# A change to a kernel

A Trainium2 kernel in Tile. Each change is traced through the code before it is run; then its result is given, and at the end why.

## The inputs

From the reference program:

~~~python
D_MODEL = 1024
BATCH = 1
SEQ = 1024
DEPTH = 1
DEC_BATCH = 1
DEC_SEQ = 1024
PAST_LEN = 128
F_WIDTH = D_MODEL
F_GROUPS = 4
F_GROUP_DIM = F_WIDTH // F_GROUPS
H_WIDTH = D_MODEL
H_ORDER = 2
N_DIR = 2
SHORT_CONV = 3
FILT_EMB = 33
FILT_BANDS = (FILT_EMB - 1) // 2
FILT_HIDDEN = 64
N_BRANCH = 2
RMS_EPS = 1e-6
DECAY_TARGET = 1e-2
FAST_DECAY_PCT = 0.3
SLOW_DECAY_PCT = 1.5
PROJ_COLS = 2 * F_WIDTH + (H_ORDER + 1) * H_WIDTH + H_WIDTH + N_BRANCH * D_MODEL
kernel_name = "fourier_hyena_gated_encoder"
_drawn_inputs = setup_inputs
def setup_inputs(seed: int = 0) -> dict:
    key = jax.random.key(seed)
    ks = jax.random.split(key, 20)
    f32 = jnp.float32
    nrm = lambda k, shape, s: jax.random.normal(k, shape, f32) * s
    base_decay = jnp.abs(jnp.linspace(math.log(DECAY_TARGET) / FAST_DECAY_PCT,
                                      math.log(DECAY_TARGET) / SLOW_DECAY_PCT,
                                      H_WIDTH, dtype=f32))
    decay = jnp.broadcast_to(base_decay, (DEPTH, N_DIR, H_ORDER, H_WIDTH))
    decay = decay + nrm(ks[11], (DEPTH, N_DIR, H_ORDER, H_WIDTH), 0.1)
    return {
        "x_prompt": nrm(ks[0], (BATCH, SEQ, D_MODEL), 1.0),
        "x_sample": nrm(ks[1], (DEC_BATCH, DEC_SEQ, D_MODEL), 1.0),
        "g_pre": 1.0 + nrm(ks[2], (DEPTH, D_MODEL), 0.02),
        "w_in": nrm(ks[3], (DEPTH, D_MODEL, PROJ_COLS), D_MODEL ** -0.5),
        "w_short": nrm(ks[4], (DEPTH, SHORT_CONV, 3 * H_WIDTH), SHORT_CONV ** -0.5),
        "filt_w1": nrm(ks[5], (DEPTH, FILT_EMB, FILT_HIDDEN), FILT_EMB ** -0.5),
        "filt_b1": nrm(ks[6], (DEPTH, FILT_HIDDEN), 0.1),
        "filt_freq1": 1.0 + nrm(ks[7], (DEPTH, FILT_HIDDEN), 0.05),
        "filt_w2": nrm(ks[8], (DEPTH, FILT_HIDDEN, FILT_HIDDEN), FILT_HIDDEN ** -0.5),
        "filt_b2": nrm(ks[9], (DEPTH, FILT_HIDDEN), 0.1),
        "filt_freq2": 1.0 + nrm(ks[10], (DEPTH, FILT_HIDDEN), 0.05),
        "filt_w3": nrm(ks[12], (DEPTH, FILT_HIDDEN, N_DIR * H_ORDER * H_WIDTH),
                       FILT_HIDDEN ** -0.5),
        "filt_decay": decay,
        "hyena_d": nrm(ks[13], (DEPTH, H_ORDER, H_WIDTH), 0.1),
        "w_fourier_out": nrm(ks[14], (DEPTH, F_WIDTH, D_MODEL), F_WIDTH ** -0.5),
        "w_hyena_out": nrm(ks[15], (DEPTH, H_WIDTH, D_MODEL), H_WIDTH ** -0.5),
        "b_merge": nrm(ks[16], (DEPTH, N_BRANCH * D_MODEL), 0.01),
        "w_out": nrm(ks[17], (DEPTH, D_MODEL, D_MODEL), D_MODEL ** -0.5),
        "g_post": 1.0 + nrm(ks[18], (DEPTH, D_MODEL), 0.02),
    }
def setup_inputs(seed=0):
    import zlib
    import numpy as np
    out = dict(_drawn_inputs(seed))
    spreads = {}
    factors = {'w_short': 4.295,
     'filt_w1': 6.69,
     'filt_b1': 8.0,
     'filt_freq1': 8.0,
     'filt_w2': 6.327,
     'filt_b2': 8.0,
     'filt_freq2': 8.0,
     'filt_w3': 6.168,
     'filt_decay': 8.0,
     'hyena_d': 3.872,
     'w_hyena_out': 4.272,
     'b_merge': 8.0,
     'g_post': 12.266,
     'w_fourier_out': 3.627}
    for name, (base, spread) in spreads.items():
        noise = np.random.default_rng([zlib.crc32(name.encode()), seed]).standard_normal(out[name].shape)
        drawn = base * np.exp(spread * noise) if base else spread * noise
        out[name] = __import__('jax').numpy.asarray(drawn.astype(out[name].dtype))
    for name, factor in factors.items():
        out[name] = (out[name] * factor).astype(out[name].dtype)
    return out
~~~

## The kernel

This version passes the check below. Parts that the changes do not touch are left out, as marked.

~~~python
import math
import re
from contextlib import ExitStack, contextmanager
import numpy as np
import concourse.bass as bass
import concourse.tile as tile
from concourse import mybir
F32 = mybir.dt.float32
F32R = mybir.dt.float32r
I32 = mybir.dt.int32
AF = mybir.ActivationFunctionType
ALU = mybir.AluOpType
MUL, ADD, SUB = ALU.mult, ALU.add, ALU.subtract
P = 128
# ... lines 15 to 31 left out
def _tables():
# ... lines 33 to 35 left out
    th = np.zeros((P, 8, 6))
    for pi, (f1, hf) in enumerate(PAIRS):
# ... lines 38 to 55 left out
        if f1 in (0, 4):
            th[:, pi] = np.stack([ct, -st, -cm, -st, -ct2, st2], axis=1)
        else:
            th[:, pi] = np.stack([ct, -st, 0 * ct, 0 * ct, st, 0 * ct], axis=1)
# ... lines 60 to 63 left out
    t["c_th"] = th.astype(np.float32)
# ... lines 65 to 76 left out
    t["c_alt"] = ae.astype(np.float32).reshape(P, 2 * 86)
# ... lines 78 to 84 left out
    t["c_chan"] = _hl(np.concatenate([cg, sg, d0], axis=1))
# ... lines 86 to 90 left out
    t["c_chx"] = xs.astype(np.float32).reshape(P, 4 * P)
# ... lines 92 to 112 left out
    t["c_vec"] = v
# ... lines 114 to 131 left out
class K:
    def __init__(self, tc, a, dbg=None):
        self.tc, self.nc, self.a = tc, tc.nc, a
        self.dbg = dbg or {}
        self.behind = None
    def split(self, h, l, src, eng="pool", heng="act"):
        nc = self.nc
        if heng == "act":
            self.rounded = nc.scalar.copy(h, src)
        else:
            nc.vector.tensor_copy(h, src)
        self.left = self.sub(eng, l, src, h)
# ... lines 144 to 156 left out
    def setup(self, ctx):
        tc, nc, a = self.tc, self.nc, self.a
        self.cp = cp = ctx.enter_context(tc.tile_pool(name="cp", bufs=1))
        self.ps = ctx.enter_context(tc.tile_pool(name="ps", bufs=2, space=bass.MemoryType.PSUM))
        self.dr = ctx.enter_context(tc.tile_pool(name="dr", bufs=1, space=bass.MemoryType.DRAM))
        def ld(name, shape, src, eng=nc.sync):
            t = cp.tile(shape, F32, name=name)
            eng.dma_start(t, src)
# ... lines 165 to 167 left out
        self.vec = cp.tile([P, 14], F32, name="vec")
        self.th = cp.tile([P, 48], F32, name="th")
        self.wsh = cp.tile([P, 72], F32, name="wsh")
        self.bm = cp.tile([P, 16], F32, name="bm")
# ... lines 172 to 275 left out
    def norm(self, b, px, pf):
# ... lines 277 to 280 left out
        for m in range(8):
            x = px.tile([P, D], F32, tag="x", name=f"x{b}_{m}", bufs=3)
            with tc.issue_after(self.stored.ins):
# ... lines 284 to 297 left out
                x = px.tile([P, D], F32, tag="x", name=f"x0_{m}", bufs=3)
            self.nc.sync.dma_start(x, self.a["x0"][m * P:(m + 1) * P, :])
            self.xs[m] = x
    ORDER = (
        "sq01D sq00A sq02A sums00D sums01D sq03A norms0 cast00 lows00 sc001D sc002D sc003D cast01 sc000D trans000 "
        "lows01 sq10A sc012A sq11A trans001 sc013D sq12D sc010D evac000 warm1 trans010 evac001 fold000 trans011 "
        "fold001 phd sq13A sums11D sc011A norms1 evac010 evac011 sums10D high00 cast10 warm1 trans020 sc100A "
        "sc101D fold010 warm4 PA001 rest00 trans021 sc102D PA000 lows10 sc103A evac020 fold011 sums21D cast11 PB00 "
        "trans101 sums20D evac021 lows11 trans100 fold020 high01 PA010 fold021 rest01 cast20 evac100 evac101 "
        "high02 lows20 fold100 cast21 lows21 PA011 trans110 fold101 trans111 PB01 evac110 sc113D PA020 trans030 "
        "rest02 evac111 syA sc112D PA021 high10 sc111A fold110 sc110A sums31D trans031 fold111 PA101 PB02 evac030 "
        "trans121 evac031 high11 trans120 rest10 PA100 PB10 sums30D evac120 PA111 rest11 evac121 fold120 cast30 "
        "fold121 fold030 cast31 trans131 high12 PA110 fold031 trans130 evac130 rest12 PB11 evac131 PA120 PA121 "
        "lows30 high03 PB12 fold130 fold131 PA030 high13 lows31 PA131 PA031 PA130 rest03 rest13 PB13 PB03 ")
    def first_half(self, pw, W, fo, px, pf, later):
        nc, tc, a = self.nc, self.tc, self.a
        xs = self.xs = {}
        ss = px.tile([P, 8], F32, tag="ss", name="ss0")
        rs = self.rs = px.tile([P, 8], F32, tag="rs", name="rs0")
        low, root, sq4 = [px.tile([P, 8], F32, name=f"{n}0", bufs=1) for n in ("low", "root", "sqr")]
        fv, we, wo, tp, xg, eo = {}, {}, {}, {}, {}, {}
        pair = lambda t: t.rearrange("p (a b) -> p a b", a=2)
        ks = lambda kp: slice(2 * kp, 2 * kp + 2)
        def load_w(kp, j):
            if kp == 1:
                t = px.tile([P, D], F32, tag=("x", "eo")[j], name=f"wf1{j}", bufs=(3, 2)[j])
                w = t[:, 0:520].rearrange("p (a b c) -> p a b c", a=2, b=2)
            else:
                w = pw.tile([P, 2, 2, 130], F32, tag="wfv", name="wfv", bufs=2)
            fv[kp, j] = w
            k = 2 * kp + j
            nc.sync.dma_start(w.rearrange("p a b c -> p (a b c)"), a["w_fv"][k * P:(k + 1) * P, 0])
        def sums(kp, j, eng):
            if kp not in we:
                we[kp] = px.tile([P, 2, 260], F32, tag="dg", name="wes", bufs=1)
                wo[kp] = pf.tile([P, 2, 256], F32, tag=f"qp{1 - kp % 2}", name="wos", bufs=1)
            w = fv[kp, j]
            self.add(eng, pair(we[kp][:, j]), w[:, :, 0], w[:, :, 1])
            self.sub(eng, pair(wo[kp][:, j]), w[:, :, 0, 0:P], w[:, :, 1, 0:P])
            if kp % 2 == 0:
                load_w(kp // 2 + 2, j)
        def cast(kp, i):
            nc.scalar.copy(W[i][0][:, ks(kp)], (we, wo)[i][kp])
        def lows(kp, i):
            self.sub("dve", W[i][1][:, ks(kp)], (we, wo)[i][kp], W[i][0][:, ks(kp)])
        def square(h, j, eng):
            x, o = xs[self.ROWS[h][j]], ss[:, 4 * h + j:4 * h + j + 1]
            if eng == "act":
                nc.scalar.activation(scrap[0], x, AF.Square, accum_out=o)
            else:
                nc.vector.tensor_tensor_reduce(scrap[1], x, x, 1.0, 0.0, MUL, ADD, o)
        def norms(h):
            q = slice(4 * h, 4 * h + 4)
            nc.scalar.activation(root[:, q], ss[:, q], AF.Sqrt, bias=eps, scale=1.0 / D)
            nc.vector.tensor_scalar(low[:, q], ss[:, q], -0.5 / D, -0.5 * RMS_EPS, op0=MUL, op1=ADD)
            nc.vector.reciprocal(rs[:, q], root[:, q])
            self.mul("dve", sq4[:, q], rs[:, q], rs[:, q])
            self.mul("dve", sq4[:, q], sq4[:, q], low[:, q])
            self.stt("dve", rs[:, q], sq4[:, q], 1.5, rs[:, q], ADD, MUL)
        def scale(h, n, j, eng):
            x, r = xs[self.ROWS[h][j]][:, 512 * n:512 * n + 512], rs[:, 4 * h + j:4 * h + j + 1]
            if eng == "dve":
                nc.vector.tensor_scalar(x, x, r, None, op0=MUL)
            else:
                nc.scalar.mul(x, x, r)
        def trans(h, kp, j):
            k = 2 * kp + j
            t = tp[h, kp, j] = self.psum("T", 2, "tpx")
            for q, m in enumerate(sorted(self.ROWS[h])):
                nc.tensor.transpose(t[:, q * P:(q + 1) * P], xs[m][:, k * P:(k + 1) * P], self.ident)
        def evac(h, kp, j):
            if j == 0:
                xg[h, kp] = px.tile([P, 2, 514], F32, tag="xg", name=f"xg0_{h}{kp}", bufs=2)
                self.cleared = nc.gpsimd.memset(xg[h, kp][:, :, 512 + h:514], 0.0)
                if h:
                    nc.scalar.copy(xg[h, kp][:, :, 512:513], fo["r6"][:, ks(kp)].unsqueeze(2))
            t, k = xg[h, kp], 2 * kp + j
            nc.scalar.activation(t[:, j, 0:512], tp[h, kp, j], AF.Copy, scale=self.gpre[:, k:k + 1])
            d = self.d_x[0][k].rearrange("p (a b) -> p a b", b=256)
            self.stored = nc.sync.dma_start(d[:, 1:3] if h else d[:, 0::3], t[:, j, 0:512].rearrange("p (a b) -> p a b", a=2))
# ... lines 378 to 387 stand in the diff
                eo[h, kp] = px.tile([P, 2, 2, 2, P], F32, tag="eo", name="eo", bufs=2)
            fw = t[:, :, 0:256].rearrange("p k (a r) -> p k r a", r=2)
            bw = t[:, :, 512:256:-1].rearrange("p k (a r) -> p k r a", r=2)
            (self.sub if e else self.add)("dve", eo[h, kp][:, :, e], fw, bw)
        def part(n, h, kp):
            t = fo[("eh", "el")[n]][:, ks(kp), :, :, P * h:P * h + P]
            return t.rearrange("p k e r a -> p (k e r) a")
        def high(h, kp):
            nc.scalar.copy(part(0, h, kp), eo[h, kp].rearrange("p k e r a -> p (k e r) a"))
        def rest(h, kp):
            self.left = self.sub("dve", part(1, h, kp), eo[h, kp].rearrange("p k e r a -> p (k e r) a"), part(0, h, kp))
        at = lambda i, k, e, m: fo[("eh", "el")[i]][:, k, e, m // 2, P * (m % 2):P * (m % 2) + P]
        def first(h, kp, e):
            for k in (2 * kp, 2 * kp + 1):
                for m in (h, 2 + h):
                    for i in range(2):
                        self.mm(p[e, m], at(0, k, e, m), W[e][i][:, k], k + i == 0 and (e == 0 or m == h), False, e == 1)
        def last(h, kp):
            for e in range(2):
                for k in (2 * kp, 2 * kp + 1):
                    for m in (h, 2 + h):
                        self.mm(p[e, m], at(1, k, e, m), W[e][0][:, k], False, k == 7, e == 1)
        def sumsof(h):
            for m in (h, 2 + h):
                if (0, m) not in p:
                    p[0, m] = self.psum("mm", 4, "pfv0")[:, 0:260]
            t = self.psum("X", 2, "pfv1")
            for i in range(2):
                p[1, 2 * i + h] = t[:, 256 * i:256 * i + 256]
        def warm(n):
            for i in range(n):
# ... lines 419 to 424 stand in the diff
        self.load_rows(1, px, pf)
        layer = self.layer = self.hidden(0, px, pf)
        next(layer)
        for j in range(2):
            load_w(1, j)
        scrap = [fo[t][:, 7].rearrange("p a b c -> p (a b c)") for t in ("eh", "el")]
        p = {}
        idle = self.psum("X", 2, "warm")
        warm(WARM)
        sumsof(0)
        idle = p[0, 1] = self.psum("mm", 4, "pfv0")[:, 0:260]
        acts = {"sq": square, "norms": norms, "sc": scale, "sums": sums, "cast": cast, "lows": lows, "trans": trans,
                "evac": evac, "fold": fold, "high": high, "rest": rest, "PA": first, "PB": last, "warm": warm}
        engines = {"A": "act", "D": "dve", "P": "pool"}
        with self.in_order():
            nc.scalar.activation(root[:, 0:1], self.ones[:, 0:1], AF.Sqrt)
            for name, at_, eng in re.findall(r"([A-Za-z]+?)(\d*)([ADP]?)(?:\s|$)", self.ORDER):
                if name in ("phd", "sy"):
                    next(layer)
                    continue
                at_ = [int(at_)] if name == "warm" else [int(d) for d in at_]
                if name == "PA" and at_[0] and (1, 1) not in p:
                    sumsof(1)
                acts[name](*at_, *([engines[eng]] if eng else []))
            self.opened = self.left
            r5 = fo["r5"].unsqueeze(2).to_broadcast([P, 8, 2])
            self.split(fo["x5"][:, :, 0:33:32], fo["x5"][:, :, 2:35:32], r5, "dve", "act")
            made = self.operands(pf)
# ... lines 453 to 461 stand in the diff
        xt = px.tile([P, 8, P], F32, tag="x", name=f"xk{b}_{k}", bufs=3)
        loaded = nc.sync.dma_start(xt.rearrange("p m c -> p (m c)"), a["x1c"][k])
        xg = px.tile([P, L + 2], F32, tag="xg", name=f"xg{b}_{k}", bufs=2)
        nc.gpsimd.memset(xg[:, L:L + 2], 0.0)
        for n in range(2):
            tp = self.psum("mm", 4, "tpx")
            for q in range(4):
                m = 4 * n + q
                self.mm(tp[:, q * P:(q + 1) * P], xt[:, m], self.diag[:, m], True, True)
            s = slice(512 * n, 512 * n + 512)
            nc.scalar.activation(xg[:, s], tp, AF.Copy, scale=self.gpre[:, k:k + 1])
            nc.sync.dma_start(self.d_x[b][k][:, s], xg[:, s])
        eo = px.tile([P, 2, 2, 256], F32, tag="eo", name="eo", bufs=2)
        fw = xg[:, 0:512].rearrange("p (a r) -> p r a", r=2)
        bw = xg[:, 1024:512:-1].rearrange("p (a r) -> p r a", r=2)
        self.add("dve", eo[:, 0], fw, bw)
        self.sub("dve", eo[:, 1], fw, bw)
        self.split(fo["eh"][:, k], fo["el"][:, k], eo, "dve", "act")
        x5 = fo["x5"][:, k]
        hi = x5[:, b:b + 33:32]
# ... lines 482 to 500 stand in the diff
        return self.mm(out, L_[1], R_[0], False, stop)
    def pfv(self, p, e, m, k, W, fo):
        r, c0 = m // 2, P * (m % 2)
        self.mm3(p[:, :(260, 256)[e]], (fo["eh"][:, k, e, r, c0:c0 + P], fo["el"][:, k, e, r, c0:c0 + P]),
                 (W[e][0][:, k], W[e][1][:, k]), k == 0, k == 7)
    def operands(self, pf):
        return [[pf.tile([P, 4, n], F32R, tag=f"{t}{i}", name=f"{t}{i}", bufs=1) for i in range(2)]
                for t, n in (("ee", 260), ("oo", 256))]
    def keep(self, made, e, m, p):
        h, l = made[e]
        self.split(h[:, m], l[:, m], p[:, :(260, 256)[e]], "dve", "act")
    def fourier_half(self, b, half, W, fo, px, pf, made=None, begun={}):
        nc = self.nc
        WE, WO = W
        def pair(shape, tag, bufs=1):
            return [pf.tile(shape, F32R, tag=f"{tag}{i}", name=f"{tag}{i}", bufs=bufs) for i in range(2)]
        kept = (0, 2) if made else ()
        made = made or self.operands(pf)
        EE, OO = made
        for e in range(2):
            for m in range(4):
                p = begun.get((e, m))
                if p is None and m not in kept:
                    p = self.psum("mm", 4, f"pfv{e}")
                    for k in range(8):
                        self.pfv(p, e, m, k, W, fo)
                if m not in kept:
                    self.keep(made, e, m, p)
                if e == (b + half == 0):
                    if m == 0:
                        p5 = self.psum("mm", 4, "pfx")[0:36, :260]
                    for k in (2 * m, 2 * m + 1):
                        for i in range(2):
                            self.mm(p5, fo["x5"][:, k], WE[i][:, k], k + i == 0, k + i == 8)
        X5, XX, PX = fo["x5t"], fo["xx"], fo["px"]
        nc.scalar.copy(X5[0:36], p5)
        self.sub("dve", X5[32:36], p5[32:36], X5[32:36])
        EX = fo["ex"]
        for i in range(2):
            for g in range(2):
# ... lines 541 to 546 stand in the diff
            pe = self.psum(tag, 2, "pse")[0:np_, :258]
            po = self.psum(tag, 2, "pso")[0:np_, :258]
            for m in range(4):
                last = (edge is None and m == 1) or m == 3
                self.mm3(pe if m < 2 else po, data(m), (seq[:, 0, e, m], seq[:, 1, e, m]), m % 2 == 0, last)
                if m == 1 and edge is not None:
                    self.mm(pe.rearrange("p (a b) -> p a b", a=3), edge, al, False, True)
            ev = pf.tile([P, 258], F32, tag="sev", name="sev", bufs=1)[0:np_]
            st = pf.tile([P, 514], F32, tag="sst", name="sst", bufs=1)[0:np_]
            nc.scalar.copy(ev, pe)
            self.add("dve", st[:, 0:258], ev, po)
            if e == 0:
                self.sub("dve", st[:, 512:257:-1], ev[:, 0:255], po[:, 0:255])
            else:
                self.stt("dve", st[:, 512:257:-1], ev[:, 0:255], -1.0, po[:, 0:255])
            nc.vector.tensor_copy(st[:, 513:514], st[:, 0:1])
            if len(out) == 2:
                self.split(out[0], out[1], st, "dve", "act")
            else:
                nc.scalar.copy(out[0][0:34], st)
                self.sub("dve", out[0][32:34], st[32:34], out[0][32:34])
        ch, cx = fo["chan"], fo["chx"]
        vec = self.vec
        PP = []
        for g in range(2):
            cs = slice(130 * g, 130 * g + P)
            PP.append(pair([P, 514], "pp", 2))
            stage(P, lambda m: (EE[0][:, m, cs], EE[1][:, m, cs]), 0, X5[:, cs], PP[g], "TX"[g])
        stage(34, lambda m: (EX[0][:, m], EX[1][:, m]), 0, XX, [PX], "T")
        for g in range(2):
            Pp, Qp = PP[g], pair([P, 514], "qp")
            co = slice(P * g, P * g + P)
            stage(P, lambda m: (OO[0][:, m, co], OO[1][:, m, co]), 1, None, Qp, "XT"[g])
            A = pf.tile([P, 1026], F32, tag="fA", name="fA", bufs=1)
            B = pf.tile([P, 1026], F32, tag="fB", name="fB", bufs=1)
            gg = 2 * half + g
            for n in range(2):
                w = (258, 256)[n]
                ns = slice(258 * n, 258 * n + w)
                pr, qr = (Pp[0][:, ns], Pp[1][:, ns]), (Qp[0][:, ns], Qp[1][:, ns])
                pP = self.psum("X", 2, "pP")[:, :w]
                self.mm3(pP, (ch[:, 0, 0:P], ch[:, 1, 0:P]), pr, True, False)
                self.mm(pP, cx[:, 0, g, :], PX[:, ns], False, True)
                pQ = self.psum("X", 2, "pQ")[:, :w]
                self.mm3(pQ, (ch[:, 0, P:2 * P], ch[:, 1, P:2 * P]), qr, True, False)
                self.mm(pQ, ch[:, 0, 2 * P:3 * P], pr[0], False, False)
                self.mm(pQ, ch[:, 0, 2 * P:3 * P], pr[1], False, False)
                self.mm(pQ, cx[:, 1, g, :], PX[:, ns], False, True)
                Ps = pf.tile([P, 258], F32, tag="fPs", name="fPs", bufs=2)
                Pm = pf.tile([P, 258], F32, tag="fPm", name="fPm", bufs=1)
                nc.scalar.copy(Ps[:, :w], pP)
                scaled = nc.scalar.activation(Pm[:, :w], pP, AF.Copy, scale=vec[:, 11:12])
                t0 = 258 * n
                w = (258, 255)[n]
                r = slice(0, w)
                self.stt("dve", A[:, t0:t0 + w], pQ[:, r], vec[:, 10:11], Ps[:, r])
                self.add("dve", B[:, t0:t0 + w], pQ[:, r], Pm[:, r])
                w = (258, 254)[n]
                r = slice(0, w)
                self.stt("dve", A[:, 1024 - t0:1024 - t0 - w:-1], pQ[:, r], vec[:, 11:12], Ps[:, r])
                summed = self.stt("dve", B[:, 1024 - t0:1024 - t0 - w:-1], pQ[:, r], vec[:, 12:13], Pm[:, r])
            if (b, half, g) == (0, 1, 1):
                self.folded = [(self.d_fz[b][2 * gg + i], t[:, 0:1024]) for i, t in enumerate((A, B))]
                continue
            eng = nc.sync if (b, half, g) == (1, 1, 0) else nc.gpsimd
            eng.dma_start(self.d_fz[b][2 * gg], A[:, 0:1024])
            stored = eng.dma_start(self.d_fz[b][2 * gg + 1], B[:, 0:1024])
            if eng is nc.sync:
                self.fz_stored = stored
        if (b, half) == (1, 1):
            self.third = summed, scaled
    def phase_fourier(self):
        tc, nc, a = self.tc, self.nc, self.a
        with ExitStack() as es:
            self.open_mm(es, "psf")
            px = es.enter_context(tc.tile_pool(name="px", bufs=1, reuse_waits="tile"))
            pw = es.enter_context(tc.tile_pool(name="fw", bufs=1, reuse_waits="tile"))
            pe = es.enter_context(tc.tile_pool(name="fe", bufs=1, reuse_waits="tile"))
            pc = es.enter_context(tc.tile_pool(name="fc", bufs=1, reuse_waits="tile"))
            pf = es.enter_context(tc.tile_pool(name="ff", bufs=1, reuse_waits="tile"))
            fo = {}
            fo["x5"] = pc.tile([P, 8, 36], F32R, name="x5")
            for t in ("r5", "r6"):
                fo[t] = pc.tile([P, 8], F32, name=t)
            fo["x5t"] = pc.tile([P, 260], F32R, name="x5t")
            fo["xx"] = pc.tile([P, 34], F32R, name="xx")
            fo["px"] = pc.tile([P, 514], F32R, name="px")
            fo["ex"] = [pc.tile([P, 4, 34], F32R, name=f"ex{i}") for i in range(2)]
            fo["seq"] = pc.tile([P, 2, 8 * 258], F32R, name="seq")
            fo["alt"] = pc.tile([P, 2 * 86], F32R, name="alt")
            fo["chan"] = pc.tile([P, 2, 3 * P], F32R, name="chan")
            fo["chx"] = pc.tile([P, 2, 2, P], F32R, name="chx")
            for t in [fo[n] for n in ("x5", "x5t", "xx", "px")] + fo["ex"]:
                if len(t.shape) > 2:
                    t = t.rearrange("p a b -> p (a b)")
                nc.vector.tensor_scalar(t, self.ones[:, 0:1].to_broadcast(list(t.shape)), 0.0, None, op0=MUL)
# ... lines 643 to 652 stand in the diff
                made, begun = None, {}
                if b == 0:
                    W = self.open_weights(pw)
                    made, begun = self.first_half(pw, W, fo, px, pf, later)
                else:
                    with tc.issue_after(behind.ins):
                        self.norm(b, px, pf)
                    for k in range(8):
# ... lines 661 to 674 stand in the diff
                    if (b, half) == (1, 1):
                        list(self.hidden(1, px, pf))
    def butterfly(self, ws, xp, xm):
        nc = self.nc
        s = ws.tile([P, 2, 2, P], F32, tag="ez", name="bs", bufs=1)
        b02, b13 = [ws.tile([P, 8, P], F32, tag="b", name=n, bufs=2) for n in ("b02", "b13")]
        b0, b2, b1, b3 = b02[:, 0:4], b02[:, 4:8], b13[:, 0:4], b13[:, 4:8]
        out = {0: b0}
        def split(g, b):
            h = ws.tile([P, 4, P], F32R, tag="bh", name="bh", bufs=2)
            l = ws.tile([P, 4, P], F32R, tag="bl", name="bl", bufs=2)
            self.split(h, l, b, "dve", "act")
            out[g] = (h, l)
        self.sub("dve", b2[:, 0:2], xp[:, 0, 0:2], xp[:, 0, 2:4])
        self.sub("dve", b2[:, 2], xp[:, 1, 3], xp[:, 1, 1])
        self.sub("dve", b2[:, 3], xp[:, 1, 0], xp[:, 1, 2])
        self.add("dve", s, xp[:, :, 0:2], xp[:, :, 2:4])
        self.add("dve", b0[:, 0::2], s[:, :, 0], s[:, :, 1])
        self.sub("dve", b0[:, 1::2], s[:, :, 0], s[:, :, 1])
        if xm is xp:
            d, z = b2[:, 1:3], s
            dn, dp = (0, 7), (3, 4)
        else:
            z = ws.tile([P, 2, 2, P], F32, tag="y", name="bs2", bufs=1)
            self.add("dve", z[:, :, 1], xm[:, :, 1], xm[:, :, 3])
            self.sub("dve", z[:, :, 0], xm[:, :, 1], xm[:, :, 3])
            d = z[:, :, 0]
            dn, dp = (0, 3), (4, 7)
        nc = self.nc
        nc.scalar.mul(z[:, :, 0], d, C8)
        nc.scalar.mul(z[:, 0, 1], z[:, 0, 1], C8)
        nc.scalar.mul(z[:, 1, 1], z[:, 1, 1], -C8)
        split(2, b2)
        at = lambda i, j: b13[:, i:j + 1:j - i]
        o = 1 if xm is not xp else -1
        self.add("dve", at(*dn), xm[:, :, 0], z[:, :, 0])
        self.add("dve", at(1, 6), z[:, :, 1], xm[:, :, 2])
        self.sub("dve", at(*dp), xm[:, ::o, 0], z[:, ::o, 0])
        self.sub("dve", at(2, 5), z[:, ::-1, 1], xm[:, ::-1, 2])
        split(1, b1)
        split(3, b3)
        return out
    def forward(self, g, pairs, B, name):
        X = self.psum("X", 2, name).rearrange("p (h r c) -> p h r c", h=2, r=2)
        if g == 0:
            for i in range(2):
                for r in range(2):
                    o = (2 * i + r) * P
                    self.mm(X[:, i, r], self.cfw0[:, o:o + P], B[:, 2 * r + i], True, True)
            return X
        h, l = B
        cf = self.cfwd
        def tab(pr, k):
            o = (2 * (pr - 2) + k) * P
            return cf[:, 0, o:o + P], cf[:, 1, o:o + P]
        for i, pr in enumerate(pairs):
            self.mm3(X[:, i], tab(pr, 0), (h[:, 0:2], l[:, 0:2]), True, False)
            self.mm3(X[:, i], tab(pr, 1), (h[:, 2:4], l[:, 2:4]), False, True)
        return X
    def filter_rates(self, n, ct, ws, behind=None):
        nc, a = self.nc, self.a
        w3 = ws.tile([P, 256], F32, tag="w3", name="w3", bufs=1)
        nc.sync.dma_start(w3[0:64], a["filt_w3"][n, ct])
        nc.sync.dma_start(w3[64:128], a["filt_w3"][n, ct])
        dec = ws.tile([P, 256], F32, tag="dec", name="dec", bufs=1)
        nc.sync.dma_start(dec, a["filt_decay"][n, ct].partition_broadcast(P))
        with self.tc.issue_after(behind.ins) if behind else ExitStack():
            nc.scalar.activation(dec, dec, AF.Abs)
        return w3, dec
    def filter_taps(self, n, ct, rates, ws):
        nc, a = self.nc, self.a
        w3, dec = rates
        w3s = ws.tile([P, 4, 256], F32R, tag="t1", name="w3s", bufs=1)
        w3h, w3l = w3s[:, 0], w3s[:, 1]
        self.split(w3h, w3l, w3, "dve", "act")
        T = [ws.tile([P, 2, 2, 2, P], F32, tag="x", name=f"T{i}", bufs=4) for i in range(2)]
        acc = ws.tile([P, 2, 2, P], F32, tag="yl", name="acc", bufs=2)
        accf = acc.rearrange("p a d c -> p (a d c)")
        for m in range(4):
            ps = self.psum("T", 2, "pft")
            ex = ws.tile([P, 512], F32, tag="yh", name="ex", bufs=2)
            for i in range(2):
# ... lines 757 to 760 left out
                nc.scalar.activation(ex[:, s], dec, AF.Exp, scale=self.vec[:, q:q + 1])
# ... lines 762 to 776 left out
        self.stt("dve", T[0][:, 0, 1, 0], db, self.vec[:, 9:10], T[0][:, 0, 1, 0])
        nc.vector.tensor_scalar(T[1][:, 1, 0, 1], T[1][:, 1, 0, 1], self.vec[:, 8:9], None, op0=MUL)
        return T
    def filter_spectrum(self, n, ct, T, ws):
# ... lines 781 to 793 left out
        B = self.butterfly(ws, xp, xm)
        for g, pairs in GROUPS:
# ... lines 796 to 798 left out
            th = lambda j: self.th[:, 6 * pairs[0] + j:6 * pairs[0] + j + 1]
            if g:
                nc.scalar.activation(tmp, X, AF.Copy, scale=th(0))
                self.stt("dve", kt[:, 0:6:5], X[:, :, 1], th(1), tmp[:, :, 0])
                self.stt("dve", kt[:, 2], X[:, 1, 0], th(4), tmp[:, 1, 1])
                self.stt("dve", kt[:, 4], X[:, 0, 0], th(1), tmp[:, 0, 1], MUL, SUB)
                self.turned = nc.scalar.mul(kt[:, 1:4:2], kt[:, 0:4:2], -1.0)
            else:
                for i, pr in enumerate(pairs):
                    R, I = X[:, i, 0], X[:, i, 1]
                    th = lambda j: self.th[:, 6 * pr + j:6 * pr + j + 1]
                    nc.scalar.activation(tmp[:, i, 0], R, AF.Copy, scale=th(0))
                    nc.scalar.activation(tmp[:, i, 1], R, AF.Copy, scale=th(3))
                    self.stt("dve", kt[:, 2 * i], I, th(1), tmp[:, i, 0])
                    self.stt("dve", kt[:, 4 + i], I, th(2), tmp[:, i, 1])
                    if i == 0:
                        t2 = ws.tile([P, P], F32, tag="y", name="kt2", bufs=1)
                        nc.scalar.activation(t2, R, AF.Copy, scale=th(4))
                        self.stt("dve", kt[:, 1], I, th(5), t2)
# ... lines 818 to 839 left out
    def inproj(self, sec, mt, b=None):
        nc, a = self.nc, self.a
        ps = self.psum("mm", 2, "pin", L)
        for q in range(2):
# ... lines 844 to 859 left out
            with self.tc.issue_after(self.behind.ins) if q and self.behind else ExitStack():
# ... lines 861 to 866 left out
    def conv(self, sec, ct, ws, name, b):
# ... lines 868 to 870 left out
        w = lambda j: self.wsh[:, ((sec - 1) * 8 + ct) * 3 + j:((sec - 1) * 8 + ct) * 3 + j + 1]
# ... lines 872 to 889 left out
    def spill_first(self, jobs, ws, wide):
# ... lines 891 to 896 left out
        for q in range(2):
            for i, (sec, c) in enumerate(jobs):
# ... lines 899 to 910 left out
                with self.tc.issue_after(last.ins) if last else ExitStack():
# ... lines 912 to 944 left out
    def conv_back(self, n, ct, B, ws):
# ... lines 946 to 948 left out
        for g, pairs in GROUPS:
# ... lines 950 to 976 left out
            for r in range(2):
                for i, pr in enumerate(pairs):
                    w = (yh[:, i, r], yl[:, i, r])
                    o = IOFF[pr]
                    if r == 0:
                        out = T4[:, 0::3]
                        R = [ci[:, hl, o + P:o + 3 * P].rearrange("p (a b) -> p a b", a=2) for hl in range(2)]
                    else:
                        out = T4[:, 1:3]
                        R = [ci[:, hl, o:o + 2 * P].rearrange("p (a b) -> p a b", a=2) for hl in range(2)]
# ... lines 987 to 1017 left out
    def phase_main(self, nct=8, nb=NB, nf=16):
        tc, nc, a = self.tc, self.nc, self.a
        with ExitStack() as es:
# ... lines 1021 to 1024 left out
            with tc.issue_after(self.fz_stored.ins):
# ... lines 1026 to 1031 left out
            with tc.issue_after(self.third[0].ins), tc.issue_after(self.third[1].ins):
# ... lines 1033 to 1047 left out
            room = mi.tile([P, 2, INVW], F32, tag="cinv", name="sums", bufs=1).rearrange("p a b -> p (a b)")
# ... lines 1049 to 1069 left out
    def branches(self, nb, nct, ws, mi):
# ... lines 1071 to 1079 left out
        Z, X, G = {}, {}, {}
        def front(i):
            b, n, c = steps[i]
            src = self.conv(1, c, ws, "v", b) if n == 0 else Z.pop(c)
            return self.conv_front(src, ws)
# ... lines 1085 to 1099 left out
        def close(i):
            if i in G:
                sg, early = G.pop(i)
                for q in range(2):
                    s = slice(512 * q, 512 * q + 512)
                    if early:
                        with tc.issue_after(self.rounded.ins):
                            nc.scalar.activation(sg[q], sg[q], AF.Silu)
                    self.mul("dve", X[i][:, s], X[i][:, s], sg[q])
        B = front(0)
        self.behind = self.normed
        gates(0)
        self.behind = None
        for i, (b, n, c) in enumerate(steps):
# ... lines 1114 to 1121 left out
            B = nxt
            for _ in range({4: 1, 3: 1, 2: 2, 1: 2}.get(len(steps) - i, 0)):
                self.spill_first(units.pop(0), ws, len(steps) - i < 3)
            z = self.gate(n, c, y, X.pop(i))
            if self.due:
                mark = mi.tile([P, 1], F32R, tag="mark", name="mark", bufs=1)
                with tc.issue_after(nc.gpsimd.tensor_copy(mark, z[:, 0:1]).ins):
                    self.due.pop(0)()
# ... lines 1130 to 1135 left out
        with tc.issue_after(self.ended.ins):
# ... lines 1137 to 1145 left out
    def sums(self, s, r):
# ... lines 1147 to 1160 left out
    def weight_sums(self):
        nc, a = self.nc, self.a
        out = []
        def put(d, src, **how):
            out.append(lambda: nc.gpsimd.dma_start(d, src, **how))
        for n, w in enumerate(("w_fo", "w_ho")):
            v = a[w].rearrange("(j i) p (h c) -> i h p j c", i=2, h=2)
            d = self.d_s[n]
            load = lambda p, src, d=d: put(d[p], src)
            more = lambda p, src, d=d: put(d[p], src, accum_op=ADD)
# ... lines 1171 to 1184 left out
    def phase_tail(self):
# ... lines 1186 to 1192 left out
        with ExitStack() as es:
# ... lines 1194 to 1198 left out
            def prepare(nm, s, c):
# ... lines 1200 to 1209 left out
                def parts(n, pool, tags, src, bufs, eng="dve"):
                    h, l = [pool.tile([P, 4, P], F32R, tag=t, name=t, bufs=bufs) for t in tags]
                    self.split(flat(h), flat(l), src, eng, "act")
# ... lines 1213 to 1257 left out
            def opened(job):
# ... lines 1259 to 1287 left out
            R, W, blocks, G = {}, {}, {}, {}
# ... lines 1289 to 1325 left out
            def load_w(i):
# ... lines 1327 to 1329 left out
                W[2 * i] = h, l
                nc.sync.dma_start(flat(l).bitcast(F32), flat(self.d_s[n % 2][p][:, i % 2 * 2:i % 2 * 2 + 2]))
            def weight(i):
                h, l = W[2 * i]
                self.split(flat(h), flat(l), flat(l).bitcast(F32), "dve", "act")
                for j in range(2):
                    W[2 * i + j] = tri(h[:, j]), tri(l[:, j])
# ... lines 1337 to 1349 left out
            def open_g(s):
                nm, b = nets[s // 28]
                e = out_of(s)[0] + (8 if nm == "h" else 0)
                nc.scalar.activation(G[s], G[s], AF.Sigmoid, bias=self.bm[:, e:e + 1])
# ... lines 1354 to 1369 left out
            def product(s):
# ... lines 1371 to 1376 left out
                self.times(t, W[s], blocks[s // 4], p in (0, 1, 5))
# ... lines 1378 to 1409 left out
            Z = {}
# ... lines 1411 to 1445 left out
            def step(t):
                for v in sorted(x for x in todo if x <= t):
                    for f, args in todo.pop(v):
                        with tc.issue_after(newest(act)), tc.issue_after(newest(dve)), tc.issue_after(self.fetched.ins):
# ... lines 1450 to 1452 left out
            def pinned(f, *args):
                with tc.issue_after(newest(act)), tc.issue_after(newest(dve)):
                    f(*args)
            row = {}
            def open_rows(job, own=False):
                u, t = job
                b, half = u // 2, u % 2
                where = [512 * half + P * (t + j) for j in range(2)]
# ... lines 1461 to 1513 left out
            act, dve, sp = self.rounded.ins.engine, self.left.ins.engine, self.filled.ins.engine
            behind = lambda: tc.issue_after(newest(sp))
            preps = [prepare("g", *job) for job in self.OPEN]
            with tc.issue_after(self.filled.ins):
                next(preps[0])
            with behind():
                next(preps[1])
            for j, q in order:
                with behind():
                    load_t(rooms[q], 0, int(j[1]) - 1)
            with tc.issue_after(self.held.ins):
# ... lines 1525 to 1560 left out
            for i, job in enumerate(gates):
# ... lines 1562 to 1598 left out
                B = ahead_of()
                past = job, A, pa, pc, u
                if to:
                    A, pa, prep = B, opened(gates[i + 1]) if i else pas[1], more
                    if 2 <= i < 6:
                        r = [cell(xp, f"x1{2 * (i % 2) + j}", f"ws{j}") for j in range(2)]
                        with tc.issue_after(self.fetched.ins):
# ... lines 1606 to 1622 left out
            with tc.issue_after(self.copied.ins):
# ... lines 1624 to 1665 left out
def _arrange(inp):
# ... lines 1667 to 1677 left out
    o["w_fv"] = A(fv.reshape(D, 2, 520))
# ... lines 1679 to 1681 left out
    o["w_short"] = A(inp["w_short"][0].reshape(3, 24, P).transpose(2, 1, 0).reshape(P, 72))
    o["g_pre"] = A(inp["g_pre"][0].reshape(8, P).T)
    o["b_merge"] = A(inp["b_merge"][0].reshape(16, P).T)
# ... lines 1685 to 1726 left out
~~~

## The check

Each version is built for the chip and then run in the instruction-level simulator with its race detector on. The run must end, and the outputs must be finite and agree with the reference within bounds. A version can fail by a data race, a semaphore race, a deadlock, NaN or inf, wrong values, a read of memory that it has not written, or a refusal by the build. The simulator fills memory that was never written with NaN and refuses most reads of bytes that still belong to an earlier tile. Tile gives a tile its slot at its first write; tiles of one tag take their slots in the order in which the code first writes them, while other ready work may be reordered; a deadlock over slots is found when the kernel is built.

## Change 1, to the kernel above

~~~diff
--- before.py
+++ after.py
@@ -378,10 +378,9 @@
             if j == 0:
                 return
             nc.scalar.copy(fo["r5" if h else "r6"][:, ks(kp)].unsqueeze(2), t[:, :, 256:257])
-            if (h, kp) < (1, 2):
-                with tc.issue_after(self.cleared.ins):
-                    for t, src in later[4 * h + kp]:
-                        nc.gpsimd.dma_start(t, src)
+            with tc.issue_after(self.cleared.ins):
+                for t, src in later[4 * h + kp]:
+                    nc.gpsimd.dma_start(t, src)
         def fold(h, kp, e):
             t = xg[h, kp]
             if e == 0:
@@ -419,6 +418,7 @@
                 self.mm(idle[:, 0:P], self.ident, self.ident, True, True)
         eps = px.tile([P, 1], F32, name="eps", bufs=1)
         nc.gpsimd.memset(eps, RMS_EPS)
+        self.spare = eps
         self.load_rows(0, px, pf)
         for j in range(2):
             load_w(0, j)
@@ -453,9 +453,7 @@
             for e in range(2):
                 for m in (0, 2):
                     self.keep(made, e, m, p[e, m])
-        with tc.issue_after(self.opened.ins):
-            for t, src in later[6] + later[7]:
-                nc.gpsimd.dma_start(t, src)
+        self.fetch(fo["el"][:, 6, 0, 0, 128:129])
         return made, {q: t for q, t in p.items() if q[1] % 2}
     def xtile(self, b, k, px, fo):
         nc, a = self.nc, self.a
@@ -482,19 +480,27 @@
         nc.scalar.copy(hi, xg[:, 512:513].to_broadcast([P, 2]))
         nc.scalar.activation(x5[:, 2 + b:35 + b:32], hi.bitcast(F32), AF.Identity, bias=xg[:, 512:513], scale=-1.0)
         return loaded
+    def fetch(self, behind):
+        if not self.tables:
+            return
+        g = self.nc.gpsimd
+        with self.tc.issue_after(g.tensor_copy(self.spare, behind).ins):
+            for t, src in self.tables.pop(0):
+                g.dma_start(t, src)
     def open_weights(self, pw):
         return [[pw.tile([P, 8, n], F32R, tag=f"{t}{i}", name=f"{t}{i}", bufs=1) for i in range(2)]
                 for t, n in (("we", 260), ("wo", 256))]
     def weights(self, pw, W, half, k):
         nc, a = self.nc, self.a
         w = pw.tile([P, 2, 2, 130], F32, tag="wfv", name="wfv", bufs=2)
-        nc.sync.dma_start(w.rearrange("p a b c -> p (a b c)"), a["w_fv"][k * P:(k + 1) * P, half])
+        got = nc.sync.dma_start(w.rearrange("p a b c -> p (a b c)"), a["w_fv"][k * P:(k + 1) * P, half])
         we = pw.tile([P, 2, 130], F32, tag="wer", name="wer", bufs=2)
         wo = pw.tile([P, 2, 128], F32, tag="wor", name="wor", bufs=2)
         self.add("dve", we, w[:, :, 0], w[:, :, 1])
         self.sub("dve", wo, w[:, :, 0, 0:128], w[:, :, 1, 0:128])
         for r, t in ((we, W[0]), (wo, W[1])):
             self.split(t[0][:, k], t[1][:, k], r.rearrange("p a b -> p (a b)"), "dve", "act")
+        return got
     def mm3(self, out, L_, R_, start, stop):
         self.mm(out, L_[0], R_[0], start, False)
         self.mm(out, L_[0], R_[1], False, False)
@@ -541,6 +547,7 @@
                 nc.vector.tensor_copy(EX[i][:, :, g:g + 33:32], EE[i][:, :, 130 * g + P:130 * g + P + 2])
         for g in range(2):
             nc.vector.tensor_copy(XX[0:36, g:g + 33:32], X5[0:36, 130 * g + P:130 * g + P + 2])
+        self.fetch(EX[1][:, 0, 0:1])
         seq = fo["seq"].rearrange("p h (e m c) -> p h e m c", e=2, m=4)
         al = fo["alt"][:, b * 86:b * 86 + 86].unsqueeze(1).to_broadcast([P, 3, 86])
         def stage(np_, data, e, edge, out, tag):
@@ -643,10 +650,10 @@
             n = 4 * 258
             seq = [(fo["seq"][:, h, n * e:n * e + n], a["c_seq"][:, h, n * e:n * e + n])
                    for e in range(2) for h in range(2)]
-            later = [[], [], seq[0:1], seq[1:2], seq[2:3] + [(fo["alt"], a["c_alt"])], seq[3:4],
-                     [(fo["chan"], a["c_chan"]), (self.vec, a["c_vec"])],
-                     [(fo["chx"].rearrange("p a b c -> p (a b c)"), a["c_chx"]), (self.th, a["c_th"]),
-                      (self.wsh, a["w_short"]), (self.bm, a["b_merge"])]]
+            later = [[], [], seq[0:1], [], seq[1:2], [(fo["alt"], a["c_alt"])], [], []]
+            self.tables = [seq[2:4], [(fo["chan"], a["c_chan"]), (self.vec, a["c_vec"]),
+                                      (fo["chx"].rearrange("p a b c -> p (a b c)"), a["c_chx"]),
+                                      (self.th, a["c_th"]), (self.wsh, a["w_short"]), (self.bm, a["b_merge"])]]
             for b in range(NB):
                 fo["eh"] = pe.tile([P, 8, 2, 2, 256], F32R, tag="eh", name="eh")
                 fo["el"] = pe.tile([P, 8, 2, 2, 256], F32R, tag="el", name="el")
@@ -661,14 +668,16 @@
                         loaded = self.xtile(b, k, px, fo)
                     with tc.issue_after(loaded.ins):
                         for d, t in self.folded:
-                            nc.gpsimd.dma_start(d, t)
+                            nc.sync.dma_start(d, t)
                     list(self.layer)
                 for half in ((0, 1), (1, 0))[b]:
                     if b + half not in (0, 2):
                         W = self.open_weights(pw)
                         with tc.issue_after(self.opened.ins) if b == 0 else ExitStack():
                             for k in range(8):
-                                self.weights(pw, W, half, k)
+                                got = self.weights(pw, W, half, k)
+                                if b == 0 and k == 1:
+                                    self.stored = got
                         behind = self.rounded
                     self.fourier_half(b, half, W, fo, px, pf, made, begun)
                     made, begun = None, {}
~~~

### Trace

1. Hunks in order.
 - `evac`: the guard `(h, kp) < (1, 2)` goes, so the loop over `later[4 * h + kp]` also runs for indices 6 and 7.
 - `first_half`: `self.spare = eps`, a [P, 1] F32 tile of `px`, bufs=1.
 - End of `first_half`: the loads of `later[6] + later[7]` become `self.fetch(fo["el"][:, 6, 0, 0, 128:129])`.
 - New method `fetch`: a Pool copy into `self.spare`, then the DMAs of one group of `self.tables`.
 - `weights`: keeps and returns its load as `got`.
 - `fourier_half`: `self.fetch(EX[1][:, 0, 0:1])` after the `EX` and `XX` copies.
 - `phase_fourier`: `later` is redistributed and `self.tables` has two groups.
 - `phase_fourier`: the folded stores move from `nc.gpsimd` to `nc.sync`, and `self.stored` is reset at b = 0, half 1, k = 1.

2. Is any table lost or loaded twice? `seq` is listed e outer, h inner: (0,0), (0,1), (1,0), (1,1). New `later`: index 2 holds `seq[0:1]`, 4 holds `seq[1:2]`, 5 holds `alt`, and the rest are empty. `evac(h, kp, 1)` reaches 4h + kp. ORDER has evac021 (index 2), evac101 (4) and evac111 (5), each once. Indices 6 and 7 meet empty lists, so removing the guard issues nothing. `self.tables[0]` is `seq[2:4]`; `self.tables[1]` holds chan, vec, chx, th, wsh and bm. All ten transfers remain, each exactly once.

3. When do the groups pop? The halves run (0,0), (0,1), (1,1), (1,0). `first_half` pops group 0, and `fourier_half(0, 0)` pops group 1. The calls in (0,1), (1,1) and (1,0) meet `if not self.tables: return`. `self.tables` is set before the loop over b, so the name exists at the first call.

4. Is anything read before its new load in program order? That would be a read of unwritten bytes, since Tile derives dependencies from that order.
 - `seq[2:4]` fills `fo["seq"][:, h, 1032:2064]`, the e = 1 half. Its first printed reader is `stage(P, ..., 1, None, Qp, ...)`, inside `fourier_half` and therefore after the fetch at the end of `first_half`.
 - `chan`, `chx` and `vec` are first read in the g loop (`ch[:, 0, 0:P]`, `cx[:, 0, g, :]`, `scale=vec[:, 11:12]`). The second fetch stands above `seq = fo["seq"].rearrange(...)`, hence above them.
 - Between the old load point and the new one lie the pfv loop, `keep`, the p5 matmuls and the `EX`/`XX` copies. None touches those tables.
 - `th`, `wsh` and `bm` have printed readers only in the filter spectrum, `conv` and `open_g`, all later. The body of `hidden` is left out, but its three steps inside `first_half` precede the old load point as well, so their position relative to the load does not change.
 
 No reader has been overtaken.

5. Are the fetch operands written and legal? For `el[:, 6, 0, 0, 128:129]`, `part(1, h, kp)` covers k in 2kp..2kp+1 and columns 128h..128h+127. So k = 6, column 128 comes from `rest(1, 3)`; "rest13" is in ORDER before PB13. `scrap` aliases only k = 7. The producer is DVE in SBUF, the reader Pool in SBUF; PSUM, which the Trainium skill bars Pool from, is not involved. `EX[1][:, 0, 0:1]` is column 0, written on 128 partitions by the g = 0 copy `EX[i][:, :, 0:33:32]`. Both sources are [P, 1], as is `spare`. A Pool `tensor_copy` into a one-column tile already occurs with `mark`. F32R as input to an arithmetic read already occurs in `split`'s subtraction.

6. Does overwriting `eps` corrupt a norm? The readers in `first_half` are the Sqrt activations of `norms(0)` and `norms(1)`, with `bias=eps`. Both stand in ORDER, so both are traced before the first fetch. The Pool write then carries a write-after-read dependency on ACT, and Tile emits the wait. The second copy follows the first as a write after write on the same partitions. The second `norm`'s opening lines are left out; no printed line stores `eps` on the object except as `spare`, so a printed path from `spare` into `norm(1)` does not exist. If a tile of the same tag were opened there, it would wait for a release after the copy in `fourier_half(0, 0)`, which is traced earlier and needs nothing from `norm`. No cycle arises that way.

7. Can the Pool queue block itself? The first copy waits for rest13, and the edges put two DMAs behind it. The second copy waits for the `EX` copies, which need EE from matmuls on `eh`, `el` and W. Those need no table of either group: `pfv` reads none of them, and `p5` reads `x5` and WE. The group 1 DMAs write once-allocated tiles without earlier printed readers. The stage matmuls with e = 0 need `seq[0:2]` and `alt`, queued from `evac`; e = 1 needs group 0. Every wait points backward.

8. Does resetting `self.stored` create a loop? `got` for k = 1 is an SP load into tag "wfv" with two slots. The previous users of those slots are the `load_w` tiles of kp = 3, released after `sums(3, j)` in `first_half`. `norm(1)` is traced later, and its loads under `issue_after(self.stored.ins)` gain only queue order behind that load. The load of k = 1 needs no "x" slot. `issue_after(self.opened.ins)` around `weights` binds DVE instructions only, as `opened` is `left`, a DVE subtraction. At b = 1 the condition `b == 0 and k == 1` is false, so nothing resets it again. The order is acyclic on the printed lines.

9. Folded stores on SP: now `issue_after(loaded.ins)` binds, since `loaded` is also an SP DMA. Could the store wait for something that waits for the store? A and B of (0,1,1) hold the single fA and fB slots until it completes. `loaded`, the load for k = 7, needs an "x" slot in `px`, released by the transposing matmuls of k = 4. Those need `diag` from `norm(1)` and PSUM "mm"; the `eo` and `eh` work touches neither fA nor fB. The next printed fA writer is `fourier_half(1, 1)`, traced afterwards. `norm` receives `pf`, and its body is left out: a scratch there under fA would close a cycle, but no printed line shows one. The data order to later readers of `d_fz` comes from Tile's tracked access, not from the queue, so moving to HWDGE loses no wait. Plain F32 stores need no cast, which the Trainium skill's page "DMA: Bandwidth & Descriptors" reserves to GpSimd.

10. Later anchors. `fz_stored` is still set only in (1,1,0) through `nc.sync`, and `self.third` is untouched. `self.opened` lost one use but still serves the weights of half 1. Space does not grow: `spare` is the existing `eps` tile held longer.

11. Weighing. No certain fault appears: every table is loaded once before its readers, and both probe columns are written. The riskiest new access is the Pool overwrite of `eps`, closed by both norms standing in ORDER ahead of `self.fetch(fo["el"][:, 6, 0, 0, 128:129])`. The residual risk is the now binding edge on the folded stores, a possible slot deadlock through the unprinted body of `norm`. The forecast is a pass.

Verdict before the run: it passes the check (chance of passing: 86 in 100).

### Result

The version passed the check.

## Why change 1 passed

A near version read memory that it had not written, or went out of bounds:

~~~text
RuntimeError: Attempt to read data for sbuf tensor seq_327 (id: 22) accessed memory that's uninitialized
~~~

From that version to this one (the hunks that bear on the fault; one other is left out):

~~~diff
--- before.py
+++ after.py
@@ -454,4 +454,5 @@
                 for m in (0, 2):
                     self.keep(made, e, m, p[e, m])
+        self.fetch(fo["el"][:, 6, 0, 0, 128:129])
         return made, {q: t for q, t in p.items() if q[1] % 2}
     def xtile(self, b, k, px, fo):
@@ -480,4 +481,11 @@
         nc.scalar.activation(x5[:, 2 + b:35 + b:32], hi.bitcast(F32), AF.Identity, bias=xg[:, 512:513], scale=-1.0)
         return loaded
+    def fetch(self, behind):
+        if not self.tables:
+            return
+        g = self.nc.gpsimd
+        with self.tc.issue_after(g.tensor_copy(self.spare, behind).ins):
+            for t, src in self.tables.pop(0):
+                g.dma_start(t, src)
     def open_weights(self, pw):
         return [[pw.tile([P, 8, n], F32R, tag=f"{t}{i}", name=f"{t}{i}", bufs=1) for i in range(2)]
@@ -540,4 +548,5 @@
         for g in range(2):
             nc.vector.tensor_copy(XX[0:36, g:g + 33:32], X5[0:36, 130 * g + P:130 * g + P + 2])
+        self.fetch(EX[1][:, 0, 0:1])
         seq = fo["seq"].rearrange("p h (e m c) -> p h e m c", e=2, m=4)
         al = fo["alt"][:, b * 86:b * 86 + 86].unsqueeze(1).to_broadcast([P, 3, 86])
@@ -643,7 +652,7 @@
                    for e in range(2) for h in range(2)]
             later = [[], [], seq[0:1], [], seq[1:2], [(fo["alt"], a["c_alt"])], [], []]
-            tables = [seq[2:4] + [(fo["chan"], a["c_chan"]), (self.vec, a["c_vec"]),
-                                  (fo["chx"].rearrange("p a b c -> p (a b c)"), a["c_chx"])],
-                      [(self.th, a["c_th"]), (self.wsh, a["w_short"]), (self.bm, a["b_merge"])]]
+            self.tables = [seq[2:4], [(fo["chan"], a["c_chan"]), (self.vec, a["c_vec"]),
+                                      (fo["chx"].rearrange("p a b c -> p (a b c)"), a["c_chx"]),
+                                      (self.th, a["c_th"]), (self.wsh, a["w_short"]), (self.bm, a["b_merge"])]]
             for b in range(NB):
                 fo["eh"] = pe.tile([P, 8, 2, 2, 256], F32R, tag="eh", name="eh")
@@ -667,11 +676,7 @@
                         with tc.issue_after(self.opened.ins) if b == 0 else ExitStack():
                             for k in range(8):
-                                got, sums = self.weights(pw, W, half, k)
-                                if b == 0 and k in (1, 3):
-                                    if k == 1:
-                                        self.stored = got
-                                    with tc.issue_after(nc.gpsimd.tensor_copy(self.spare, sums[:, 0, 0:1]).ins):
-                                        for t, src in tables[k // 2]:
-                                            nc.gpsimd.dma_start(t, src)
+                                got = self.weights(pw, W, half, k)
+                                if b == 0 and k == 1:
+                                    self.stored = got
                         behind = self.rounded
                     self.fourier_half(b, half, W, fo, px, pf, made, begun)
~~~

The riskiest spot is the place of the table loads in program order, the order from which Tile derives dependencies. `fourier_half(0, 0)` runs before the half 1 weights loop. Its `stage(P, ..., 1, None, Qp, ...)` reads `seq[:, 0, e, m]` with e = 1, columns 1032 to 2063 of each part. `self.fetch(fo["el"][:, 6, 0, 0, 128:129])` at the end of `first_half` loads `seq[2:4]` before that call. `self.fetch(EX[1][:, 0, 0:1])` loads `chan`, `vec` and `chx` ahead of the g loop that reads them.

The near version put `seq[2:4]`, `chan`, `vec` and `chx` in `tables[0]` and issued that under `if b == 0 and k in (1, 3)`, inside the loop over `self.weights` for half 1. For b = 0 the half 0 test `b + half not in (0, 2)` is false, so `fourier_half(0, 0)` came first and no load stood ahead of its read. The message names `seq_327`; the reader is likely the e = 1 `mm3`, as e = 0 was loaded from `evac`.

The deciding rule comes from the message and the task's check: a version can fail by a read of memory that it has not written, and here the read of `seq` was refused. `chan`, `vec` and `chx` had the same fault there, not run that far.

On a chip. No chip run of this version is shown, and a pass in the simulator leaves that open.

The trace in hindsight. The forecast was right. Step 4 decided it: it set each table's first printed reader against its new load, the very order the near version broke. Step 2 is false in "All ten transfers remain": four of `seq`, one `alt` and six in `self.tables[1]` make eleven. The other counts hold: n = 1032, `evac` indices 2, 4 and 5, column 128 from `rest(1, 3)`, and the load for k = 7 waiting on k = 4. Step 9 left a slot cycle through the unprinted `norm` open, and step 6 a use of `eps` there; the pass settles both for this version in the simulator. Steps 4, 6 and 9 leaned on left-out bodies, and step 9's `diag` from `norm(1)` is a guess.

To carry over. When constant-table loads are moved later to smooth DMA traffic, list each table's first reader across all loop trips and check that the load is traced before it, remembering trips that a condition skips.
